# A change to a kernel

A Trainium2 kernel in raw Bass. Each change is traced through the code before it is run; then its result is given, and at the end why.

## The inputs

From the reference program:

~~~python
D_MODEL = 1024
BATCH = 1
SEQ = 2048
DEPTH = 1
DEC_BATCH = 8
DEC_SEQ = 1
PAST_LEN = 512
PAGE_SIZE = 128
D_MIX = D_MODEL
C_CONV = D_MIX // 2
N_HEADS = 8
HEAD_DIM = (D_MIX - C_CONV) // N_HEADS
N_KV_HEADS = 2
GROUP = N_HEADS // N_KV_HEADS
CONV_W = 31
N_IDX_HEADS = 4
IDX_DIM = 64
TOPK_MAX = 256
N_META = 16
NUM_BUCKETS = 32
MAX_DISTANCE = 128
Q_BLOCK = 128
EPS = 1e-6
LN_EPS = 1e-5
PROJ_SIZES = (C_CONV, C_CONV, C_CONV,
              N_HEADS * HEAD_DIM, N_KV_HEADS * HEAD_DIM,
              N_KV_HEADS * HEAD_DIM, N_HEADS * HEAD_DIM,
              N_IDX_HEADS * IDX_DIM, IDX_DIM, N_IDX_HEADS)
PROJ_SPLITS = tuple(int(s) for s in np.cumsum(PROJ_SIZES)[:-1])
D_IN = int(sum(PROJ_SIZES))
kernel_name = "hymba_conformer_dsa_decode_step"
_drawn_inputs = setup_inputs
def setup_inputs(seed: int = 0) -> dict:
    key = jax.random.key(seed)
    ks = jax.random.split(key, 17)
    n_pages = PAST_LEN // PAGE_SIZE
    n_pool = (DEC_BATCH * n_pages * 5) // 4
    nrm = jax.random.normal
    page_table = jax.random.permutation(ks[6], n_pool)[:DEC_BATCH * n_pages].reshape(DEC_BATCH, n_pages).astype(jnp.int32)
    return {
        "x_prompt": nrm(ks[0], (BATCH, SEQ, D_MODEL), jnp.float32),
        "x_sample": nrm(ks[1], (DEC_BATCH, DEC_SEQ, D_MODEL), jnp.float32),
        "cache_k": nrm(ks[2], (DEPTH, n_pool, PAGE_SIZE, N_KV_HEADS, HEAD_DIM), jnp.float32),
        "cache_v": nrm(ks[3], (DEPTH, n_pool, PAGE_SIZE, N_KV_HEADS, HEAD_DIM), jnp.float32),
        "cache_idx_k": nrm(ks[4], (DEPTH, n_pool, PAGE_SIZE, IDX_DIM), jnp.float32),
        "state_conv": 0.5 * nrm(ks[5], (DEPTH, DEC_BATCH, CONV_W - 1, C_CONV), jnp.float32),
        "page_table": page_table,
        "meta_tokens": nrm(ks[7], (N_META, D_MODEL), jnp.float32),
        "rel_bias": 0.5 * nrm(ks[8], (NUM_BUCKETS, N_HEADS), jnp.float32),
        "norm_g": 1.0 + 0.05 * nrm(ks[9], (DEPTH, D_MODEL), jnp.float32),
        "w_in": nrm(ks[10], (DEPTH, D_MODEL, D_IN), jnp.float32) * D_MODEL ** -0.5,
        "conv_w": nrm(ks[11], (DEPTH, CONV_W, C_CONV), jnp.float32) * CONV_W ** -0.5,
        "conv_b": 0.02 * nrm(ks[12], (DEPTH, C_CONV), jnp.float32),
        "conv_ln_g": 1.0 + 0.05 * nrm(ks[13], (DEPTH, C_CONV), jnp.float32),
        "conv_ln_b": 0.02 * nrm(ks[14], (DEPTH, C_CONV), jnp.float32),
        "w_out": nrm(ks[15], (DEPTH, D_MIX, D_MODEL), jnp.float32) * D_MIX ** -0.5,
        "final_norm_g": 1.0 + 0.05 * nrm(ks[16], (D_MODEL,), jnp.float32),
    }
def setup_inputs(seed=0):
    import zlib
    import numpy as np
    out = dict(_drawn_inputs(seed))
    spreads = {}
    factors = {'rel_bias': 3.731, 'conv_b': 5.936, 'conv_ln_g': 3.434, 'conv_ln_b': 8.0}
    for name, (base, spread) in spreads.items():
        noise = np.random.default_rng([zlib.crc32(name.encode()), seed]).standard_normal(out[name].shape)
        drawn = base * np.exp(spread * noise) if base else spread * noise
        out[name] = __import__('jax').numpy.asarray(drawn.astype(out[name].dtype))
    for name, factor in factors.items():
        out[name] = (out[name] * factor).astype(out[name].dtype)
    return out
~~~

## The kernel

This version passes the check below. Parts that the changes do not touch are left out, as marked.

~~~python
import concourse.bass as bass
from concourse import mybir
from contextlib import ExitStack
import math
import numpy as np
f32 = mybir.dt.float32
f32r = mybir.dt.float32r
bf16 = mybir.dt.bfloat16
i32 = mybir.dt.int32
ALU = mybir.AluOpType
ACT = mybir.ActivationFunctionType
AX = mybir.AxisListType
D = 1024
KC = D // 128
SEQ, META = 2048, 16
LP = SEQ + META
P = 128
NT = -(-LP // P)
LAST = NT - 1
LREM = LP - LAST * P
SROW, NS = 32, 8
C = 512
CC = C // 128
NH, HD, NKV, GRP = 8, 64, 2, 4
IH = 4
TAPS = 31
PAST, PAGE = 512, 128
NPAGE = PAST // PAGE
LS = PAST + 1
# ... lines 30 to 33 left out
NEG = -1.0e30
# ... lines 35 to 49 left out
BANDX = 384
# ... lines 51 to 99 left out
        self.jobs = jobs
# ... lines 101 to 107 left out
def load_weights(eng, t, mem, n):
    w3 = t.w_in[0].rearrange("(c p) n -> p c n", p=128)
    cols = chunk_columns(*CHUNKS[n // NCHUNK][n % NCHUNK])
    at = 0
    for a, k in cols:
        eng.dma_start(mem.wst[:, n % 2, :, at:at + k], w3[:, :, a:a + k]).then_inc(mem.w_ld[n % 2], 32 // len(cols))
# ... lines 114 to 123 left out
def project_norm_and_keys(nc, t, mem):
    jobs = [("xT", 0)]
# ... lines 126 to 135 left out
    with ExitStack() as ctx:
        sb = lambda n, s, d=f32: ctx.enter_context(nc.sbuf_tensor(n, s, d))
        sem = lambda n: ctx.enter_context(nc.semaphore(n))
# ... lines 139 to 159 left out
        pe_job, act_job, dve_job = sem("pe_job0"), sem("act_job0"), sem("dve_job0")
# ... lines 161 to 166 left out
        ikp = index_pages(mem)
# ... lines 168 to 176 left out
        def _(sp):
# ... lines 178 to 185 left out
            def write_natural(i):
                sp.wait_ge(nat_done, i + 1)
                n = natst[:, i % 2]
                for p0, rows, what in ([(0, P, "p")] if i < LAST else [(0, LREM, "p"), (SROW, NS, "s")]):
                    r = slice(i * P, i * P + rows)
# ... lines 191 to 193 left out
                    q = slice(p0, p0 + rows)
# ... lines 195 to 209 left out
            for i in range(NT + 1):
                if i < NT:
                    if i + XS < NT:
                        load_x(i + XS)
                    if i < HALF:
                        sp.wait_ge(dve_job, J.count(J.jobs.index(("xT", i)) + 1, ("xT", "ikT")))
                        sp.dma_start(t.d_xh[i], mem.xh[:, slot(i)].rearrange("p c t -> p (c t)").bitcast(f32)).then_inc(spill[i], 16)
                        sp.dma_start(t.d_xl[i], mem.xl[:, slot(i)].rearrange("p c t -> p (c t)").bitcast(f32)).then_inc(spill[i], 16)
                    if i < LAST:
                        for n in range(2 * i, 2 * i + 2):
                            mem.numbers.append(page_no(sp, ptab, n, t.cache_idx_k))
                            sp.dma_start(ikp[:, n, :], t.cache_idx_k[0, bass.ds(mem.numbers[n], 1)].rearrange("o s d -> (o s) d"))\
# ... lines 222 to 235 left out
            sp.wait_ge(pages_in, 16 * NS * NPAGE)
# ... lines 237 to 239 left out
        def _(pool):
            nc.gpsimd.memset(mhalf[:, :], -0.5).then_inc(pool_step, 1)
            for i in range(NT):
# ... lines 243 to 250 left out
                nc.gpsimd.tensor_scalar(ms[:, i:i + 1], ssq[:, i:i + 1], 1.0 / D, EPS, ALU.mult, ALU.add).then_inc(pool_step, 1)
# ... lines 252 to 254 left out
        def _(act):
# ... lines 256 to 263 left out
            nc.scalar.activation(wnh[:, :, :], wn[:, :, :], ACT.Copy).then_inc(w_hi, 1)
            for n, (kind, i) in enumerate(J.jobs):
# ... lines 266 to 269 left out
                if kind == "xT":
# ... lines 271 to 273 left out
                    nc.scalar.activation(mem.xh[:, slot(i)].rearrange("p c t -> p (c t)"), u, ACT.Copy).then_inc(act_job, 1)
                elif kind == "nat":
                    if i >= 2:
                        nat_written(act, i - 2)
                    nc.scalar.activation(natst[:, i % 2, 0:256], u[:, 0:256], ACT.Copy)
                    nc.scalar.activation(natst[:, i % 2, 256:384].rearrange("p (a d) -> p a d", a=2),
                                         u[:, 256:320].unsqueeze(1).to_broadcast([128, 2, 64]), ACT.Copy).then_inc(nat_done, 1)
                    nc.scalar.activation(mem.iw[:, i], u[:, 320:324], ACT.Copy, scale=float(IH) ** -0.5).then_inc(act_job, 1)
                elif kind == "bias":
                    nc.scalar.activation(rrow[:, :], u[0:NH, 0:BANDX], ACT.Copy).then_inc(act_job, 1)
                else:
                    nc.scalar.activation(mem.ikh[:, i * P:(i + 1) * P], u[:, 0:128], ACT.Copy).then_inc(act_job, 1)
        @block.vector
        def _(dve):
            def scale(i):
                dve.wait_ge(rstd_done, i + 1)
                if i >= 2:
                    dve.wait_ge(pe_job, J.jobs.index(("xT", i - 2)) + 1)
# ... lines 292 to 294 left out
            scale(0)
            for n, (kind, i) in enumerate(J.jobs):
                u = psum[:, n % 4]
                if kind == "xT":
                    if i + 1 < NT:
                        scale(i + 1)
                    dve.wait_ge(act_job, n + 1)
# ... lines 302 to 304 left out
                elif kind == "ikT":
                    dve.wait_ge(act_job, n + 1)
                    nc.vector.tensor_tensor(out=mem.ikl[:, i * P:(i + 1) * P], in0=u[:, 0:128],
                                            in1=mem.ikh[:, i * P:(i + 1) * P].bitcast(f32), op=ALU.subtract).then_inc(dve_job, 1)
        @block.tensor
        def _(pe):
            ident = part(mem.cst, "ident")
            for n, (kind, i) in enumerate(J.jobs):
                u = psum[:, n % 4]
                if n >= 4:
                    pe.wait_ge(act_job, n - 3)
                    if J.count(n - 3, ("xT", "ikT")):
                        pe.wait_ge(dve_job, J.count(n - 3, ("xT", "ikT")))
                if kind == "xT":
# ... lines 319 to 321 left out
                    for c in range(KC):
                        last = nc.tensor.transpose(u[:, c * P:(c + 1) * P], xs[:, i % 2, c * P:(c + 1) * P], ident)
                elif kind == "nat":
                    if i == 0:
                        pe.wait_ge(w_lo, 1)
                    pe.wait_ge(dve_job, J.count(J.jobs.index(("xT", i)) + 1, ("xT", "ikT")))
# ... lines 328 to 335 left out
                else:
                    pe.wait_ge(nat_done, i + 1)
                    last = nc.tensor.transpose(u[:, 0:128], natst[:, i % 2, 256:384], ident)
# ... lines 339 to 343 left out
CHUNKS = (INDEXER + OTHERS, OTHERS[:IQ_AT] + INDEXER + OTHERS[IQ_AT:])
NCHUNK = len(CHUNKS[0])
SCORE_AT = {(0, 0): 0, (0, 13): 1, (1, 6): 2}
GROUPS = [[16, 15, 14], [13, 12, 11, 10], [9, 8, 7, 6, 5, 4, 3, 2]]
GMAX = max(len(g) for g in GROUPS)
SCOLS = max(sum(width(i) for i in g) for g in GROUPS)
# ... lines 350 to 361 left out
def select_jobs():
    jobs, late = [], []
    def put_late():
        jobs.extend(late)
        late.clear()
    for h, blocks in enumerate(HALVES):
        for c, (name, j) in enumerate(CHUNKS[h]):
            if (h, c) in SCORE_AT:
# ... lines 370 to 380 stand in the diff
                    continue
                if b == 0 and (h, c) == KEYS_AT:
                    wide = [(g, n) for g in range(2) for n in range(NKV)]
                    jobs += [("kT", *x) for x in wide] + [("kD", *x) for x in wide] + [("kT", 2, 0)]
                if b == 0 and (h, c - 1) == KEYS_AT:
                    jobs.append(("kD", 2, 0))
                if not (name == "iq" and max(blocks[b]) < 2):
                    jobs.append(("proj", h, c, b))
# ... lines 389 to 393 left out
def project_and_select(nc, t, mem):
    jobs = select_jobs()
# ... lines 396 to 398 left out
    for n, j in enumerate(jobs):
        if j[0] == "proj":
# ... lines 401 to 404 left out
    with ExitStack() as ctx:
        sb = lambda n, s, d=f32: ctx.enter_context(nc.sbuf_tensor(n, s, d))
        sem = lambda n: ctx.enter_context(nc.semaphore(n))
# ... lines 408 to 415 left out
        sig = sb("sig", [128, 3, W3])
        ut = sb("ut", [128, 2, 2, 3, CB])
        r = mem.relu_stage
        kn = mem.uw[:, 2 * KC * P:2 * KC * P + NT * P].rearrange("p (i n d) -> p i n d", n=NKV, d=HD)
        kpage = key_pages(mem)
# ... lines 421 to 429 stand in the diff
        G3 = lambda n, *s, d=f32: sb(n, [128, *s], d)
        n_amax, n_lo, n_hi, n_T = G3("amax", GMAX), G3("lo", 2, GMAX), G3("hi", 2, GMAX), G3("T", 2, GMAX)
        n_kt, n_k4, n_slope, n_sum4 = G3("kt", GMAX), G3("k4", GMAX), G3("slope", GMAX), G3("sum4", GMAX)
        n_m8s = run[:, 0:GMAX * 32].rearrange("p (c o e) -> p c o e", o=4, e=8)
        n_m8, n_hot = G3("m8", GMAX, 8), G3("hot", GMAX, 8)
        n_gap, n_num, n_jj, n_jc, n_more = G3("gap", 2, GMAX), G3("num", GMAX), G3("jj", GMAX), G3("jc", GMAX), G3("more", GMAX)
        n_above, n_tie_room, n_tiny, n_zero = G3("above", GMAX), G3("tie_room", GMAX), G3("tiny", GMAX), G3("zero", GMAX)
        n_ge, n_lt, n_upd = G3("ge", GMAX, d=i32), G3("lt", GMAX, d=i32), G3("upd", GMAX, d=i32)
        n_gef, n_fall = G3("gef", GMAX), G3("fall", GMAX, d=i32)
        flag, flagT, flag1, flagi = G3("flag", 32), G3("flagT", 32), G3("flag1", 1), G3("flagi", 1, d=i32)
# ... lines 440 to 446 stand in the diff
        pe_job, act_job = sem("pe_job1"), sem("act_job1")
        staged, combined = sem("staged"), sem("combined")
        out_s = [sem(f"out_s{s}") for s in range(2)]
        added = sem("added")
        zero_pad, iks_done, we_done = sem("zero_pad"), sem("iks_done"), sem("we_done")
# ... lines 452 to 455 left out
        staged_jobs = [(n, *CHUNKS[j[1]][j[2]], j[1], j[3]) for n, j in enumerate(jobs) if j[0] == "proj"
# ... lines 457 to 480 left out
        def write_masks(eng, g):
            for k, i in enumerate(GROUPS[g]):
                eng.wait_ge(mask_ready, selected(g) + k + 1)
                eng.dma_start(t.d_mask[i, :, 0:width(i)], scores[:, score_col(g, k):].bitcast(bf16)[:, 0:width(i)])\
# ... lines 485 to 490 left out
        def _(sp):
# ... lines 492 to 494 left out
            def store_staged(m):
                job, kind, j, hh, b = staged_jobs[m]
                s0, k = slots(hh, b)
                cols = slice(s0 * P, (s0 + k) * P)
                tiles = HALVES[hh][b]
                tok = slice(tiles[0] * P, (tiles[-1] + 1) * P)
                s = m % 2
                if kind == "ua":
                    q, n_ut = ut_of[hh, j, b]
                    sp.wait_ge(act_job, act_no(n_ut))
# ... lines 505 to 508 left out
                if kind in ("iq", "q"):
                    if kind == "iq" and hh == 1 and j == 0 and b == 0:
                        sp.wait_ge(pe_job, max(x for x in score_jobs if jobs[x][1] in GROUPS[1]) + 1)
                    for part_no, src in enumerate((hst, lst)):
                        for side in range(2):
                            rows = slice(64 * side, 64 * side + 64)
                            to = slice(64 * part_no, 64 * part_no + 64)
                            if kind == "iq":
                                sp.dma_start(iqs[to, 2 * j + side, cols].bitcast(f32),
                                             src[rows, s, 0:k * P].bitcast(f32)).then_inc(out_s[s], 16)
                            else:
                                head = j + 4 * side
                                sp.dma_start(t.d_q[tiles[0]:tiles[-1] + 1, to, head, :].rearrange("i p t -> p i t"),
                                             src[rows, s, 0:k * P].bitcast(f32).rearrange("p (i t) -> p i t", t=P))\
# ... lines 523 to 538 left out
            for n, (h, c) in enumerate(uses):
# ... lines 540 to 545 left out
                if (h, c) in PAGES_AT:
                    part_no = PAGES_AT.index((h, c))
                    if part_no == 0:
                        sp.wait_ge(pe_job, jobs.index(("kT", 2, 0)) + 1)
                    if part_no >= 2:
                        sp.wait_ge(w_lo, len(uses) + part_no - 3)
                    m = NS * NPAGE // 4
# ... lines 553 to 571 left out
        def _(pool):
            def low(n):
                pool.wait_ge(w_hi, n + 1)
                nc.gpsimd.tensor_tensor(out=wl[:, n % 2], in0=wst[:, n % 2], in1=wh[:, n % 2].bitcast(f32),
                                        op=ALU.subtract).then_inc(w_lo, 1)
            low(0)
            nc.gpsimd.memset(iqpad[:, :], 0.0).then_inc(zero_pad, 1)
# ... lines 579 to 587 stand in the diff
                if n not in stage_no:
                    continue
                m = stage_no[n]
                _, kind, j, hh, b = staged_jobs[m]
                k = slots(hh, b)[1] * P
# ... lines 593 to 605 left out
        def _(act):
            def high(n):
# ... lines 608 to 610 left out
                nc.scalar.activation(wh[:, n % 2], wst[:, n % 2], ACT.Copy).then_inc(w_hi, 1)
            high(0)
            high(1)
            nc.scalar.activation(negative[:, :], part(mem.cst, "ident"), ACT.Copy, scale=-1.0).then_inc(negative_done, 1)
            masks_at = {min(n for n, j in enumerate(jobs) if j[0] == "score" and j[1] in GROUPS[g]): g - 1 for g in range(1, len(GROUPS))}
            rows_at = {jobs.index(("proj", 0, NCHUNK - 1, b)): b for b in range(len(HALVES[0]))}
            bias_rows_at = first[0, 4]
            for n, job in enumerate(jobs):
# ... lines 619 to 632 left out
                if job[0] == "proj":
# ... lines 634 to 636 left out
                    if kind == "ub":
                        if j or h:
                            made(act, max(m for m, s in enumerate(staged_jobs) if s[0] < n and s[1] == "ua"))
                        nc.scalar.activation(sig[:, b, 0:k], u[:, 0:k], ACT.Sigmoid).then_inc(act_job, 1)
# ... lines 641 to 644 left out
                        made(act, m - 2)
                        slot_free(act, m - 2)
                    if kind in ("iq", "q"):
                        if h == 0 and b == 0:
                            cols = u[:, 2 * P + SROW:2 * P + SROW + NS]
# ... lines 650 to 657 stand in the diff
                                    nc.scalar.activation(qpad[rows, j + 4 * side::NS * NH + NH], cols[rows],
                                                         ACT.Copy, scale=0.125).then_inc(qpad_done, 1)
                        nc.scalar.activation(fst[:, s, 0:k], u[:, 0:k], ACT.Copy, scale=0.125)
                        nc.scalar.activation(hst[:, s, 0:k], u[:, 0:k], ACT.Copy, scale=0.125).then_inc(staged, 1)
                    elif kind == "ua":
                        nc.scalar.activation(fst[:, s, 0:k], u[:, 0:k], ACT.Copy).then_inc(staged, 1)
                    else:
                        nc.scalar.activation(ust[:, s, 0:k], u[:, 0:k], ACT.Silu).then_inc(staged, 1)
                elif job[0] == "score":
# ... lines 667 to 669 left out
                    nc.scalar.activation(r[:, m % 2, 0:job[4]], u[:, 0:job[4]], ACT.Relu).then_inc(act_job, 1)
                elif job[0] == "uT":
# ... lines 672 to 677 left out
                    nc.scalar.activation(ut[:, q % 2, :, 0:k].rearrange("p e i c -> p i e c"),
                                         u[:, 0:k * P].rearrange("p (i e c) -> p i e c", e=2, c=CB), ACT.Copy).then_inc(act_job, 1)
                elif job[0] in ("kT", "kD"):
                    to = mem.kh if job[0] == "kT" else mem.kl
                    tok = slice(KEYS[job[1]][0] * P, width(KEYS[job[1]][-1]))
                    k = tok.stop - tok.start
                    if job[1] < 2:
                        nc.scalar.activation(to[:, job[2], tok], u[:, 0:k], ACT.Copy).then_inc(act_job, 1)
                    else:
                        nc.scalar.activation(to[:, :, tok], u[:, 0:NKV * k].rearrange("p (n t) -> p n t", t=k), ACT.Copy)\
                          .then_inc(act_job, 1)
# ... lines 689 to 695 stand in the diff
                    nc.scalar.activation(sscore[SROW:SROW + NS, :], u[SROW:SROW + NS, 0:LS], ACT.Copy).then_inc(act_job, 1)
            write_masks(act, len(GROUPS) - 1)
        @block.tensor
        def _(pe):
            ident = part(mem.cst, "ident")
            def arrived(n):
                if n in stage_no:
                    pe.wait_ge(staged, stage_no[n] + 1)
                else:
                    pe.wait_ge(act_job, act_no(n))
            for n, job in enumerate(jobs):
                u = psum[:, n % 4]
                if n >= 4:
                    arrived(n - 4)
                if job[0] == "proj":
                    _, h, c, b = job
                    w = uses.index((h, c))
# ... lines 713 to 722 left out
                elif job[0] == "score":
# ... lines 724 to 728 left out
                    for b0 in range(0, k, 512):
                        bn = min(512, k - b0)
                        nc.tensor.matmul(u[:, b0:b0 + bn], q, mem.ikh[:, a + b0:a + b0 + bn], start=True, stop=False)
                        last = nc.tensor.matmul(u[:, b0:b0 + bn], q, mem.ikl[:, a + b0:a + b0 + bn], start=False, stop=True)
                elif job[0] == "uT":
                    m = stage_of_u[job[1:]]
                    made(pe, m)
                    for e in range(slots(job[1], job[3])[1]):
                        last = nc.tensor.transpose(u[:, e * P:(e + 1) * P], ust[:, m % 2, e * P:(e + 1) * P], ident)
                elif job[0] == "kT":
# ... lines 739 to 742 left out
                    for head in heads:
                        for i in tiles:
                            k = P if i < LAST else LREM
                            for side in range(2):
                                last = nc.tensor.matmul(u[64 * side:64 * side + 64, at:at + k], kn[0:k, i, head], ident[0:k, 0:k],
                                                        start=(at % 512 == 0), stop=False, skip_group_check=True)
                            at += k
                elif job[0] == "kD":
                    pe.wait_ge(negative_done, 1)
                    tok = slice(KEYS[job[1]][0] * P, width(KEYS[job[1]][-1]))
                    k = tok.stop - tok.start
                    for a, b, keys in ([(x, x + 512, mem.kh[:, job[2], tok.start + x:tok.start + x + 512]) for x in (0, 512)] if job[1] < 2
                                       else [(n * k, n * k + k, mem.kh[:, n, tok]) for n in range(NKV)]):
                        last = nc.tensor.matmul(u[:, a:b], negative[:, :], keys, start=False, stop=True, skip_group_check=True)
                elif job[0] == "we":
                    pe.wait_ge(we_done, 1)
                    last = nc.tensor.matmul(u[0:NS * IH, 0:NS], we[SROW:SROW + NS, :], ident[SROW:SROW + NS, SROW:SROW + NS],
# ... lines 760 to 776 stand in the diff
                    last = nc.tensor.matmul(u[SROW:SROW + NS, PAST:LS], ws[:, :], srelu[:, PAST:LS], start=True, stop=True)
                last.then_inc(pe_job, 1)
        @block.vector
        def _(dve):
            V = nc.vector
            dr = V.drain
            TT = lambda out, a, b, op: V.tensor_tensor(out=out, in0=a, in1=b, op=op)
# ... lines 784 to 789 stand in the diff
            sw_job = jobs.index(("sw", 0))
            m = 0
            for gno, tiles in enumerate(GROUPS):
                G = len(tiles)
                amax, kt, k4, slope, sum4, num, jj, jc, more, above, tie_room, tiny, zero, ge, lt, upd, gef, fall, m8s, m8, hot = [
                    x[:, 0:G] for x in (n_amax, n_kt, n_k4, n_slope, n_sum4, n_num, n_jj, n_jc, n_more, n_above, n_tie_room,
# ... lines 796 to 800 left out
                sc = [scores[:, score_col(gno, c):score_col(gno, c) + width(i)] for c, i in enumerate(tiles)]
                for c, i in enumerate(tiles):
# ... lines 803 to 806 left out
                    for head in range(IH):
                        for a, n in pieces(i):
                            dve.wait_ge(act_job, act_no(score_jobs[m]))
# ... lines 810 to 815 left out
                            else:
                                V.scalar_tensor_tensor(o, r[:, m % 2, 0:n], w, o, ALU.mult, ALU.add).then_inc(added, 1)
# ... lines 818 to 823 left out
                for c, i in enumerate(tiles):
                    k = width(i) - i * P
                    o = sc[c][:, i * P:i * P + k]
                    TT(o, o, part(mem.cst, "causal")[:, 0:k], ALU.add)
                    if i == LAST:
                        dve.wait_ge(act_job, act_no(sw_job))
                        dr()
                        V.tensor_reduce(amax[own, c:c + 1], sscore[own, :], AX.X, ALU.max, apply_absolute_value=True)
                        V.memset(sc[c][own, :], NEG)
                        dr()
                        V.tensor_copy(sc[c][own, 0:LS], sscore[own, :])
                dr()
                V.tensor_scalar(hi[:, 0, :], amax[:, :], 1.0001, 1e-30, ALU.mult, ALU.add)
                V.memset(hi[:, 1, :], 0.0)
                V.memset(lo[:, 1, :], float(LP))
                V.tensor_scalar(k4[:, :], kt[:, :], -4.0, None, ALU.add)
# ... lines 840 to 844 left out
                V.tensor_reduce(sum4[:, :], m8s[:, :, :, 7], AX.X, ALU.add)
                V.tensor_reduce(slope[:, :], m8s[:, :, :, 3], AX.X, ALU.add)
                dr()
                TT(slope[:, :], slope[:, :], sum4[:, :], ALU.subtract)
# ... lines 849 to 851 left out
                def inside():
                    TT(gef[:, :], T[:, 0, :], lo[:, 0, :], ALU.is_le)
                    TT(num[:, :], T[:, 0, :], hi[:, 0, :], ALU.is_ge)
                    TT(jj[:, :], lo[:, 0, :], hi[:, 0, :], ALU.add)
                    dr()
                    TT(fall[:, :], gef[:, :], num[:, :], ALU.max)
# ... lines 858 to 861 left out
                def count(at, into):
                    for c, i in enumerate(tiles):
                        V.tensor_scalar(hit[:, 0:width(i)], sc[c], at[:, c:c + 1] if len(at.shape) == 2 else at[:, c], 0.0,
                                        ALU.is_ge, ALU.add, accum_out=into[:, c:c + 1])
                        dr()
                def narrow():
                    count(T[:, 0, :], T[:, 1, :])
                    TT(ge[:, :], T[:, 1, :], kt[:, :], ALU.is_ge)
                    TT(lt[:, :], T[:, 1, :], kt[:, :], ALU.is_lt)
# ... lines 871 to 876 left out
                V.tensor_scalar(gef[:, :], ge[:, :], 8.0, -4.0, ALU.mult, ALU.add)
                TT(num[:, :], T[:, 1, :], k4[:, :], ALU.subtract)
                dr()
                TT(num[:, :], num[:, :], gef[:, :], ALU.add)
                dr()
                TT(num[:, :], num[:, :], slope[:, :], ALU.mult)
                dr()
                TT(T[:, 0, :], T[:, 0, :], num[:, :], ALU.add)
# ... lines 885 to 887 left out
                def between():
                    TT(gap[:, :, :], lo[:, :, :], hi[:, :, :], ALU.subtract)
                    TT(num[:, :], lo[:, 1, :], k4[:, :], ALU.subtract)
# ... lines 891 to 895 left out
                    V.scalar_tensor_tensor(num[:, :], num[:, :], 0.125, gap[:, 0, :], ALU.add, ALU.mult)
                    dr()
                    TT(T[:, 0, :], lo[:, 0, :], num[:, :], ALU.subtract)
                    dr()
                    TT(T[:, 0, :], T[:, 0, :], hi[:, 0, :], ALU.min)
# ... lines 901 to 913 left out
                def eight_below():
                    for c, i in enumerate(tiles):
# ... lines 916 to 918 left out
                        TT(run[:, 0:width(i)], run[:, 0:width(i)], s, ALU.add)
# ... lines 920 to 922 left out
                    TT(jj[:, :], kt[:, :], hi[:, 1, :], ALU.subtract)
                    TT(num[:, :], lo[:, 0, :], m8[:, :, 7], ALU.is_ge)
# ... lines 925 to 927 left out
                    TT(more[:, :], more[:, :], num[:, :], ALU.is_gt)
# ... lines 929 to 943 left out
                V.tensor_scalar(jc[:, :], jj[:, :], 8.0, -1.0, ALU.min, ALU.add)
                dr()
                TT(hot[:, :, :], iota, B8(jc[:, :]), ALU.is_equal)
                dr()
                TT(hot[:, :, :], hot[:, :, :], m8[:, :, :], ALU.mult)
                dr()
                V.tensor_reduce(T[:, 0, :], hot[:, :, :], AX.X, ALU.add)
                dr()
                TT(hot[:, :, :], m8[:, :, :], B8(T[:, 0, :]), ALU.is_gt)
                dr()
                V.tensor_reduce(above[:, :], hot[:, :, :], AX.X, ALU.add)
                dr()
                TT(tie_room[:, :], jj[:, :], above[:, :], ALU.subtract)
                dr()
                for c, i in enumerate(tiles):
# ... lines 959 to 962 left out
                    V.tensor_tensor_scan(k, e, e, 0.0, ALU.add, ALU.max)
# ... lines 964 to 966 left out
                    V.scalar_tensor_tensor(scores[:, score_col(gno, c):].bitcast(bf16)[:, 0:w], s, T[:, 0, c:c + 1], k,
                                           ALU.is_gt, ALU.add).then_inc(mask_ready, 1)
# ... lines 969 to 980 left out
def attend_and_convolve(nc, t, mem):
# ... lines 982 to 997 left out
    ptjobs = [("page", 0), ("page", 1), ("own", 0)] + [("page", b) for b in range(2, NS)] + [("sT", 0), ("sP", 0)]
# ... lines 999 to 1013 left out
    with ExitStack() as ctx:
        sb = lambda n, s, d=f32: ctx.enter_context(nc.sbuf_tensor(n, s, d))
        sem = lambda n: ctx.enter_context(nc.semaphore(n))
# ... lines 1017 to 1036 left out
        bc = early[0:32, 0:LS]
        sS = early[0:NS * NH, LS:2 * LS]
        m16 = early[0:NS, 2 * LS:3 * LS]
        qp = early[:, 3 * LS:3 * LS + NS * NS * NH].rearrange("p (a b) -> p a b", a=NS)
        rel = sb("rel", [32, NH])
        relrep = sb("relrep", [32, NS, NH])
        own = early[0:NS, 3 * LS + NS * NS * NH:3 * LS + NS * NS * NH + 256]
        ownT = sb("ownT", [128, NS])
        flags_at = 3 * LS + NS * NS * NH + 256
# ... lines 1046 to 1103 left out
        def _(sp):
            sp.dma_start(qp[:, :, :].rearrange("p a b -> p (a b)"), t.d_qs).then_inc(s_in, 16)
            sp.dma_start(own[:, 0:128], t.nk_s[0, :, 0].rearrange("b n d -> b (n d)")).then_inc(s_in, 16)
            sp.dma_start(own[:, 128:256], t.nv_s[0, :, 0].rearrange("b n d -> b (n d)")).then_inc(s_in, 16)
            sp.dma_start(m16b[:, :], t.d_mask[LAST, SROW:SROW + NS, 0:LS]).then_inc(s_in, 16)
            sp.dma_start(bc[:, :], t.consts[0:32, NCONST + BANDX:NCONST + BANDX + LS]).then_inc(c_in, 16)
# ... lines 1110 to 1128 left out
            def load_windows(q):
                if q:
                    sp.wait_ge(pe_pt, last_conv(q - 1))
                else:
                    sp.wait_ge(uw_zero, 1)
                    sp.wait_ge(pe_pt, pt_no["page", NS - 1] + 1)
                main = WPT * LAST
                for r in range(2):
# ... lines 1137 to 1150 left out
                    sp.dma_start(uw[a1:a1 + 1, NWP:NW, :], t.d_un[b:b + 1, SROW:SROW + NS, NT, :]).then_inc(uw_in, 16)
# ... lines 1152 to 1161 left out
            sp.dma_start(flip[:, :, :].rearrange("p a b -> p (a b)"),
                         t.consts[:, NCONST + BANDX + LS:NCONST + BANDX + LS + 256]).then_inc(fc_in, 16)
# ... lines 1164 to 1186 left out
        def _(pool):
# ... lines 1188 to 1198 left out
            def band_mask(n):
# ... lines 1200 to 1211 left out
                if n == 0:
                    pool.wait_ge(b16_in, 16 * NH)
                    G.tensor_tensor(out=bm[:, s, 0, 0:k], in0=band16[:, :], in1=mask[:, s, a:a + k], op=ALU.add).then_inc(bm_ready, 1)
                    return
                G.tensor_tensor(out=bm[:, s, :, 0:k], in0=band[:, :, j0:j0 + k],
                                in1=mask[:, s, a:a + k].unsqueeze(1).to_broadcast([128, NH, k]), op=ALU.add).then_inc(bm_ready, 1)
# ... lines 1218 to 1246 left out
        def _(act):
            A = nc.scalar
            def evac(job, out, src):
                act.wait_ge(pe_pt, pt_no[job] + 1)
                A.activation(out, src, ACT.Copy).then_inc(act_pt, 1)
# ... lines 1252 to 1261 left out
            A.activation(relrep[:, :, :], rel[:, :].unsqueeze(1).to_broadcast([32, NS, NH]), ACT.Copy).then_inc(rel_done, 1)
            act.wait_ge(s_in, 64)
            A.activation(m16[:, :], m16b[:, :], ACT.Copy, scale=-NEG, bias=NEG).then_inc(m16_done, 1)
# ... lines 1265 to 1316 left out
        def _(dve):
            V = nc.vector
            dr = V.drain
            TT = lambda out, a, b, op: V.tensor_tensor(out=out, in0=a, in1=b, op=op)
            job = u_no["S", 0]
            dve.wait_ge(pe_u, job + 1)
            V.tensor_copy(sS[:, :], U[0:NS * NH, job % 2, 0:LS]).then_inc(dve_u, 1)
# ... lines 1324 to 1330 left out
            V.tensor_scalar(spick[:, :], part(mem.cst, "e8t")[0:NS * NH, 0:NS], sS[:, PAST:LS], None, ALU.mult).then_inc(spick_done, 1)
            V.memset(L[:, 0:2, LP:LW], 0.0).then_inc(pad_done, 1)
            def sample_out():
                dve.wait_ge(pe_pv, NS + 1)
                for side in range(2):
                    rows = slice(64 * side, 64 * side + 64)
# ... lines 1337 to 1339 left out
            def convolved(e, q, a, k):
# ... lines 1341 to 1344 left out
                TT(yc[:, :, c].rearrange("p n a -> p a n"), pt[:, 0:k * NW].rearrange("p (a n) -> p a n", n=NW),
                   cbt[:, c].unsqueeze(2).to_broadcast([128, k, NW]), ALU.add).then_inc(conv_out, 1)
            def sums(k):
                V.tensor_reduce(norm_flat(k, s1[:, k % 2]), norm_windows(k, yc), AX.X, ALU.add).then_inc(s1_done, 1)
            def subtract_mean(k):
                y, n = norm_windows(k, yc), norm_count(k)
                dve.wait_ge(act_pt, act_copies(("M", k)))
                TT(y, y, norm_flat(k, mean[:, k % 2]).unsqueeze(len(y.shape) - 1).to_broadcast(y.shape), ALU.subtract).then_inc(sub_done, 1)
            def square_sums(k):
                n = norm_count(k)
                dve.wait_ge(y2_done, k + 1)
                V.tensor_reduce(s2[:, k % 2, 0:n], y2[:, 0:n, :], AX.X, ALU.add).then_inc(s2_done, 1)
            def normalise(k):
                y = norm_windows(k, yc)
                dve.wait_ge(rs_done, k + 1)
                TT(y, y, norm_flat(k, rs[:, k % 2]).unsqueeze(len(y.shape) - 1).to_broadcast(y.shape), ALU.mult).then_inc(yn_done, 1)
# ... lines 1361 to 1384 left out
            for p, (i, j) in enumerate(pairs):
# ... lines 1386 to 1391 left out
                for side in range(sides(p)):
                    head, b = (j + 4 * side if p else 0), (2 * p + side) % 4
                    m = 0
                    for a, k in bank_pieces(i):
# ... lines 1396 to 1401 left out
                        for x0, x1, far in spans:
                            in1 = mask[:, s, x0:x1] if far is not None else bm[:, s, head, x0 - bs:x1 - bs]
                            last = V.tensor_tensor_reduce(out=L[:, b, x0:x1], in0=u[:, x0 - a:x1 - a], in1=in1,
                                                          scale=1.0, scalar=3 * NEG, op0=ALU.add, op1=ALU.max, accum_out=mx[:, b, m:m + 1])
# ... lines 1406 to 1438 left out
        def _(pe):
            ident = part(mem.cst, "ident")
# ... lines 1441 to 1460 left out
            def page(b):
# ... lines 1462 to 1468 left out
            T.transpose(take_pt(("own", 0))[:, 0:NS], own[:, 0:128], ident[0:NS, 0:NS]).then_inc(pe_pt, 1)
            for b in range(NS):
                pe.wait_ge(act_pt, act_copies(("page", b)))
                T.matmul(S[0:NS * NH, 0:PAST], qp[:, b, :], pts[:, b % 3, :], start=(b == 0), stop=False).then_inc(pe_pv, 1)
# ... lines 1473 to 1484 left out
            T.matmul(S[0:NS * NH, PAST:LS], rr, bc[:, PAST:LS], start=False, stop=True).then_inc(pe_u, 1)
# ... lines 1486 to 1512 left out
            def products(p, b, k):
# ... lines 1514 to 1516 left out
                for e in range(k):
                    rows = min(P, width(i) - (b + e) * P)
# ... lines 1519 to 1561 left out
            T.matmul(take_pt(("sP", 0))[0:NS, 0:NS * NH], spick[:, :], ident[0:64, 0:64], start=True, stop=True).then_inc(pe_pt, 1)
# ... lines 1563 to 1619 left out
def mix_out(nc, t, mem):
    order = [i for b in BLOCKS for i in b]
    NB = len(BLOCKS)
    with ExitStack() as ctx:
        sb = lambda n, s, d=f32: ctx.enter_context(nc.sbuf_tensor(n, s, d))
        sem = lambda n: ctx.enter_context(nc.semaphore(n))
# ... lines 1626 to 1664 left out
        def _(sp):
# ... lines 1666 to 1679 left out
            def load_x(n):
# ... lines 1681 to 1685 left out
                for p0, rows, what, r0 in tile_rows(i):
                    src = {"meta": t.meta_tokens, "x": t.x_prompt[0], "sample": t.x_sample[:, 0, :]}[what]
                    sp.dma_start(xr[p0:p0 + rows, n % 2, :], src[r0:r0 + rows, :]).then_inc(x_in[n % 2], 16)
# ... lines 1689 to 1706 left out
            sp.dma_start(t.nconv_s[0, :, TAPS - 2, :].rearrange("s (b c) -> s b c", c=CB),
                         t.d_un[:, SROW:SROW + NS, NT, :].rearrange("b s c -> s b c")).then_inc(uso_out, 16)
            for n, i in enumerate(order):
# ... lines 1710 to 1717 left out
                rows = [(META, P - META, "p", 0)] if i == 0 else \
# ... lines 1719 to 1731 left out
        def _(pool):
            G = nc.gpsimd
            G.memset(xr[:, 0, :], 0.0).then_inc(zeroed, 1)
            def attention_low(c):
                pool.wait_ge(w_hi, W_ORDER.index(c) + 1)
# ... lines 1737 to 1752 left out
        def _(act):
            A = nc.scalar
            def w_high(c):
                act.wait_ge(w_ld[c % CC], 16 * (NQ + 2))
                A.activation(wh[:, c, :], wst[:, c, :], ACT.Copy).then_inc(w_hi, 1)
# ... lines 1758 to 1763 left out
            def highs(n):
# ... lines 1765 to 1771 left out
                A.activation(fh[:, s, CC:KC], am[:, s], ACT.Copy).then_inc(hi_done, 1)
            def squares(n):
# ... lines 1774 to 1778 left out
                A.activation(ms[:, n:n + 1], ssq[:, n:n + 1], ACT.Sqrt, scale=1.0 / D, bias=eps6[:, :]).then_inc(rstd_done, 1)
# ... lines 1780 to 1801 left out
        def _(dve):
            V = nc.vector
            dr = V.drain
            TT = lambda out, a, b, op: V.tensor_tensor(out=out, in0=a, in1=b, op=op)
            V.memset(eps6[:, :], EPS).then_inc(eps_set, 1)
            n = 0
            def conv_low(c):
                dve.wait_ge(w_hi, W_ORDER.index(c) + 1)
                TT(wl[:, c, :], wst[:, c, :], wh[:, c, :].bitcast(f32), ALU.subtract).then_inc(conv_lo, 1)
# ... lines 1811 to 1820 left out
            for what, k in dve_schedule:
                if what == "tile":
# ... lines 1823 to 1827 left out
                    TT(res[:, s, :], O[:, s, :], xr[:, s, :], ALU.add).then_inc(res_done, 1)
# ... lines 1829 to 1834 left out
                TT(gc[:, k % 2, :, 0:w], y[:, k % 2, :, 0:w], gc[:, k % 2, :, 0:w], ALU.mult).then_inc(block_done, 1)
# ... lines 1836 to 1870 left out
        self.cst, self.iw, self.xh, self.xl, self.ikh, self.ikl = cst, iw, xh, xl, ikh, ikl
        self.scores, self.rrow = scores, rrow
def build(nc, t):
# ... lines 1874 to 1886 left out
    with ExitStack() as ctx:
        sb = lambda n, s, d=f32: ctx.enter_context(nc.sbuf_tensor(n, s, d))
        cst = sb("cst", [128, NCONST])
        lg, lb = sb("lg", [128, CC]), sb("lb", [128, CC])
        with ExitStack() as carry:
# ... lines 1892 to 1895 left out
            kept = dict(kh=keys, kl=iqs[:, :, :].rearrange("p h t -> p (h t)")[:, 0:NKV * NT * P].rearrange("p (n t) -> p n t", n=NKV),
                        uw=uw, ptab=sc("ptab", [1, NS * NPAGE], i32), pg_in=carry.enter_context(nc.semaphore("pg_in")), numbers=[])
            halves = lambda at: uw[:, at:at + 2 * KC * P].rearrange("p (s x) -> p s x", s=2)
            with ExitStack() as proj:
                sp = lambda n, s, d=f32: proj.enter_context(nc.sbuf_tensor(n, s, d))
                mem = OnChip(cst=cst, lg=lg, lb=lb, iw=sp("iw", [128, NT, IH]),
                             xh=sp("xh", [128, SLOTS, KC, P], f32r), xl=sp("xl", [128, SLOTS, KC, P], f32r),
                             ikh=keys[:, 0, :], ikl=keys[:, 1, :],
                             scores=sp("scores", [128, SCOLS]), rrow=sp("rrow", [NH, BANDX]),
                             wst=halves(0).rearrange("p s (c m) -> p s c m", m=P), relu_stage=halves(2 * KC * P), iqs=iqs,
                             w_ld=[proj.enter_context(nc.semaphore(f"w_ld{s}")) for s in range(2)], **kept)
# ... lines 1907 to 1962 left out
~~~

## The check

Each version is built for the chip and then run in the instruction-level simulator with its race detector on. The run must end, and the outputs must be finite and agree with the reference within bounds. A version can fail by a data race, a semaphore race, a deadlock, NaN or inf, wrong values, a read of memory that it has not written, or a refusal by the build. The simulator fills memory that was never written with NaN and refuses most reads of bytes that still belong to an earlier tile.

## Change 1, to the kernel above

~~~diff
--- before.py
+++ after.py
@@ -370,11 +370,11 @@
                 put_late()
                 g = SCORE_AT[h, c]
                 if g == 0:
-                    jobs += [("page", b) for b in range(NS // 2)] + [("proj", 0, 0, 0), ("proj", 0, 1, 0), ("we", 0)]
-                    jobs += [("page", b) for b in range(NS // 2, NS)]
+                    jobs += [("page", 0), ("proj", 0, 0, 0), ("proj", 0, 1, 0), ("we", 0)]
+                    jobs += [("page", e) for e in range(1, NS // 2)]
                 for k, i in enumerate(GROUPS[g]):
                     jobs += [("score", i, head, a, n) for head in range(IH) for a, n in pieces(i)]
-                    if (g, k) == (0, 0):
+                    if (g, k) == (0, 1):
                         jobs += [("ss", 0), ("sw", 0)]
             for b in range(len(blocks)):
                 if (h, b) == (0, 0) and c < 2:
@@ -421,9 +421,9 @@
         negative = sb("negative", [128, P], f32r)
         hit = sb("hit", [128, LP], bf16)
         run = sb("run", [128, LP])
-        iqpad = sb("iqpad", [64, NS * NS * IH])
+        iqpad = sb("iqpad", [128, NS // 2 * NS * IH])
         qpad = sb("qpad", [128, NS * NS * NH])
-        iks = sb("iks", [64, NS])
+        iks = sb("iks", [128, NS // 2])
         we = sb("we", [SROW + NS, NS * IH])
         ws = sb("ws", [NS * IH, NS])
         sscore = run[0:SROW + NS, 0:LS]
@@ -440,7 +440,7 @@
         psum = ctx.enter_context(nc.psum_tensor("psum1", [128, 4, UNIT], f32))
         scores = mem.scores
         ikp = index_pages(mem)
-        ikTs = scores[0:64, SCOLS - NS * PAST:].rearrange("p (b s) -> p b s", b=NS)
+        ikTs = scores[:, SCOLS - NS // 2 * PAST:].rearrange("p (b s) -> p b s", b=NS // 2)
         srelu = run[0:NS * IH, UNIT:UNIT + LS]
         x_ld = [sem(f"x_ld{s}") for s in range(HALF)]
         w_hi, w_lo = sem("w_hi1"), sem("w_lo1")
@@ -579,9 +579,6 @@
             nc.gpsimd.memset(qpad[:, :], 0.0).then_inc(zero_pad, 1)
             low(1)
             nc.gpsimd.memset(ut[:, :, :, :, :], 0.0).then_inc(ut_zero, 1)
-            own = slice(LAST * P + SROW, LAST * P + SROW + NS)
-            nc.gpsimd.tensor_tensor(out=iks[:, :], in0=mem.ikh[0:64, own].bitcast(f32), in1=mem.ikl[0:64, own].bitcast(f32),
-                                    op=ALU.add).then_inc(iks_done, 1)
             for n, job in enumerate(jobs):
                 if n in w_turn:
                     low(w_turn[n])
@@ -650,8 +647,9 @@
                             act.wait_ge(zero_pad, 2)
                             if kind == "iq":
                                 for side in range(2):
-                                    nc.scalar.activation(iqpad[:, 2 * j + side::NS * IH + IH], cols[64 * side:64 * side + 64],
-                                                         ACT.Copy, scale=0.125)
+                                    for half in range(2):
+                                        nc.scalar.activation(iqpad[64 * half:64 * half + 64, half * IH + 2 * j + side::NS * IH + 2 * IH],
+                                                             cols[64 * side:64 * side + 64, half::2], ACT.Copy, scale=0.125)
                             else:
                                 for side in range(2):
                                     rows = slice(64 * side, 64 * side + 64)
@@ -689,7 +687,7 @@
                 elif job[0] == "we":
                     nc.scalar.activation(ws[:, :], u[0:NS * IH, 0:NS], ACT.Copy).then_inc(act_job, 1)
                 elif job[0] == "page":
-                    nc.scalar.activation(ikTs[:, job[1]], u[0:64, 0:PAST], ACT.Copy).then_inc(act_job, 1)
+                    nc.scalar.activation(ikTs[:, job[1]], u[:, 0:PAST], ACT.Copy).then_inc(act_job, 1)
                 elif job[0] == "ss":
                     nc.scalar.activation(srelu, u[0:NS * IH, 0:LS], ACT.Relu).then_inc(act_job, 1)
                 elif job[0] == "sw":
@@ -760,17 +758,18 @@
                                             start=True, stop=True)
                 elif job[0] == "page":
                     for g in range(NPAGE):
-                        last = nc.tensor.matmul(u[0:64, g * PAGE:(g + 1) * PAGE], ikp[:, job[1] * NPAGE + g, :], ident,
-                                                start=True, stop=True)
+                        for side in range(2):
+                            last = nc.tensor.matmul(u[64 * side:64 * side + 64, g * PAGE:(g + 1) * PAGE],
+                                                    ikp[:, (2 * job[1] + side) * NPAGE + g, :], ident, start=True, stop=True)
                 elif job[0] == "ss":
-                    arrived(jobs.index(("page", NS - 1)))
-                    pe.wait_ge(iks_done, 1)
-                    for b in range(NS):
+                    arrived(jobs.index(("page", NS // 2 - 1)))
+                    pe.wait_ge(iks_done, 2)
+                    for b in range(NS // 2):
                         q = iqpad[:, b * NS * IH:(b + 1) * NS * IH]
-                        nc.tensor.matmul(u[0:NS * IH, 0:PAST], q, ikTs[:, b], start=(b == 0), stop=(b == NS - 1))
-                    for b in range(NS):
+                        nc.tensor.matmul(u[0:NS * IH, 0:PAST], q, ikTs[:, b], start=(b == 0), stop=(b == NS // 2 - 1))
+                    for b in range(NS // 2):
                         q = iqpad[:, b * NS * IH:(b + 1) * NS * IH]
-                        last = nc.tensor.matmul(u[0:NS * IH, PAST:LS], q, iks[:, b:b + 1], start=(b == 0), stop=(b == NS - 1))
+                        last = nc.tensor.matmul(u[0:NS * IH, PAST:LS], q, iks[:, b:b + 1], start=(b == 0), stop=(b == NS // 2 - 1))
                 elif job[0] == "sw":
                     arrived(n - 1)
                     nc.tensor.matmul(u[SROW:SROW + NS, 0:PAST], ws[:, :], srelu[:, 0:PAST], start=True, stop=True)
@@ -784,6 +783,11 @@
             own = slice(SROW, SROW + NS)
             TT(we[own, :].rearrange("p (b h) -> p b h", h=IH), part(mem.cst, "e4")[own].rearrange("p (b h) -> p b h", h=IH),
                mem.iw[own, LAST].unsqueeze(1).to_broadcast([NS, NS, IH]), ALU.mult).then_inc(we_done, 1)
+            new = slice(LAST * P + SROW, LAST * P + SROW + NS)
+            for side in range(2):
+                rows = slice(64 * side, 64 * side + 64)
+                TT(iks[rows, :], mem.ikh[rows, new][:, side::2].bitcast(f32), mem.ikl[rows, new][:, side::2].bitcast(f32),
+                   ALU.add).then_inc(iks_done, 1)
             V.memset(flag[:, :], 0.0)
             V.memset(n_tiny[:, :], TINY)
             V.memset(n_zero[:, :], 0.0)
~~~

### Trace

1. Hunks in order.
 - select_jobs: eight `page` jobs become four, in the order page 0, two projections, `we`, pages 1 to 3. `ss` and `sw` move from after tile k=0 to after k=1 of group 0.
 - SBUF: `iqpad` [64, 256] becomes [128, 128], `iks` [64, 8] becomes [128, 4].
 - `ikTs` moves from 64 partitions × 4096 columns of `scores` to 128 partitions × 2048 columns.
 - Pool: the `iks` add and its `iks_done` increment go.
 - ACT: the `iqpad` copies split over `half`; the page evacuation takes all 128 rows of `u`.
 - PE: `page` does two sides per g, `ss` runs four blocks and waits `iks_done` for 2.
 - DVE: two adds write `iks`, each incrementing `iks_done`.

2. Page jobs. For job e the matmul reads `ikp[:, (2 * job[1] + side) * NPAGE + g, :]`. At e=0 it reads pages 0..3 (side 0) and 4..7 (side 1); at e=1, pages 8..15; at e=3, pages 24..31. That is 32 pages, the count loaded by phase 1 (`NS * NPAGE`). Side s lands in rows 64s..64s+63 of `u`, columns 0..511, one bank. Each output column is written once per half by a `start=True` matmul. Can side 1's clear damage side 0? The Trainium skill's PSUM page says the clear covers only the quadrants written and only bits, not data, and nothing accumulates here. Different column tiles may use one bank at the same time on disjoint partitions, so there is no bank fault between the two PE writes.

3. Evacuation: `ikTs[:, job[1]]` from `u[:, 0:PAST]`, 128 rows of 512, all written in step 2. The increment sits on the last matmul (side 1, g=3), and PE matmuls complete in program order, so ACT's read follows them all. Reuse of `u` is held by `arrived(n - 4)`.

4. The overlay. Group widths, with width(i) = min(128(i+1), 2064) as the slices imply, are 2064+2048+1920 = 6032, 6400 for group 1 and 6656 for group 2, so SCOLS = 6656. `ikTs` now spans 6656−2048 = 4608..6656; before, 2560..6656. Does a score tile written before `ss` hit it? `score_col` is left out. The tiles share SCOLS columns, and tile 16 (2064 wide) had to stay clear of columns from 2560 up, so it starts at 496 or below. Packed from 0, tile 16 is 0..2064, tile 15 is 2064..4112 and tile 14 is 4112..6032. Only tile 14 overlaps, and its score jobs are listed after `ss`.
 Is DVE's write of tile 14 after PE's read in `ss`? DVE does `dve.wait_ge(act_job, act_no(score_jobs[m]))`; that ACT copy is behind ACT's `ss` evacuation on a strict FIFO, which needs PE's `ss` complete. Closed. This also explains k=1: tile 15 no longer touches the overlay.

5. Does the page evacuation overwrite pages not yet read? `index_pages` is left out. `ikp` holds 32 pages of 64 columns on 128 partitions, 2048 columns. The new column range lies inside the old one, but rows 64..127 there are new. Pages over those columns would also have occupied rows 0..63, where the old copies ran while later pages were still unread. No printed line puts a reader there.

6. `iqpad`. Destination columns are `half * IH + 2 * j + side` with step NS*IH + 2*IH = 40. For j=0, side=0, half=0: 0, 40, 80, 120. For j=1, side=1, half=1: 7, 47, 87, 127, still below 128. Always four. The source `half::2` of eight columns gives sequences half, half+2, half+4, half+6, also four. Column 40e + 4·half + head is block e, position 4(2e+half)+head, hence sequence 2e+half: the (sequence, head) order of M=32. The rest is zeroed by Pool's memset of all 128 partitions, and ACT waits `zero_pad` at 2 first. The partition starts are 0 or 64 on each side, four combinations; each instruction keeps 64 rows, and the source is PSUM f32.

7. `ss`. Block b multiplies 128 rows of `iqpad` with `ikTs[:, b]`. Column 4(2b)+h has values only in rows 0..63, which hold sequence 2b; column 4(2b+1)+h only in rows 64..127, sequence 2b+1. Other columns add zero. At b=0 columns 0..7 fill; at b=3, columns 24..31. `start=(b == 0)` and `stop` at 3 bound the group; column 512 forms a second group in the next bank, so its `start` clears nothing of the first.
 Are the `iqpad` writes complete? They carry no increment, but `arrived(jobs.index(("page", NS // 2 - 1)))` waits for ACT's page 3 copy, later on the FIFO than both index projections, which stand at jobs 1 and 2.

8. `iks`. DVE reads rows 64..127 of `ikh` and `ikl` too. Who wrote those? Phase 1 copies the key twice, `u[:, 256:320].unsqueeze(1).to_broadcast([128, 2, 64])`, transposes all 128 columns, and writes `mem.ikh[:, ...]` and `mem.ikl[:, ...]` on all partitions. Rows 64..127 therefore duplicate the key. `new` is columns 2080..2087; `side::2` gives four: 0,2,4,6 or 1,3,5,7, matching the rows of step 7. Both inputs and the output start in one quadrant, so the Vector hang condition is not met. Each add covers its own half of `iks`, so all bytes are written before the wait.

9. Semaphore `iks_done`: two DVE increments, wait 2, so both are needed. The removed Pool increment leaves no third source in the printed lines. `ikh` shares `keys` with `kh`, written later by ACT's `kT` copies; those follow `ss` in the job order, and `ss` waited on the reads. The bitcast keeps four-byte elements, so the stride of 2 survives it.

10. Timing of `sw`. DVE waits `act_no(sw_job)` in its third loop, after all three tiles' adds. `sw` stands before tile 14's jobs, and neither it nor `ss` waits on DVE's third loop, so no cycle arises. `sscore` (columns 0..512 of `run`) and `srelu` (from UNIT) are read before `m8s` takes columns 0..127, since that printed use follows the copy. Lines 818 to 823 are left out. `arrived(n - 1)` for `sw` still names `ss`, adjacent in the list, and `ws` was copied earlier on the ACT FIFO.

11. Names. The printed index calls use `("page", NS // 2 - 1)`, present once in the list. DVE's `own` is not rebound; the new slice is `new`. `iqpad` and `iks` shrink per partition, so space is not at issue.

12. The riskiest access is the wider `ikTs` under `scores` with `ss` delayed past tile 15. It closes through 4112 ≤ 4608 and the `act_no(score_jobs[m])` wait for tile 14. Row and column pairing of pages, queries and own keys agrees. What remains is in `score_col`, `index_pages` and unprinted references to page jobs. The forecast is a pass.

Verdict before the run: it passes the check (chance of passing: 88 in 100).

### Result

The version passed the check. It also gave the right result on a Trainium2 chip.

## Why change 1 passed

A near version failed with a data race:

~~~text
RaceCondition: Serialization hazard (Pool instruction with Q7 core 4 reading SBUF partitions 64-79 then Pool instruction with Q7 core 0 reading SBUF partitions 64-79): the earlier instruction is Pool instruction #46 and engine Pool is only synchronized with Pool instructions through #42 when the current instruction issues; two Q7 cores both reading, or both writing, the same 16 SBUF partitions at the same time can corrupt data and hang the Pool engine (seen on trn2 hardware). Make the Pool engine wait for the earlier instruction's completion before it issues the current one.
Earlier instruction:
[cut]
~~~

From that version to this one:

~~~diff
--- before.py
+++ after.py
@@ -580,9 +580,4 @@
             low(1)
             nc.gpsimd.memset(ut[:, :, :, :, :], 0.0).then_inc(ut_zero, 1)
-            own = slice(LAST * P + SROW, LAST * P + SROW + NS)
-            for side in range(2):
-                rows = slice(64 * side, 64 * side + 64)
-                nc.gpsimd.tensor_tensor(out=iks[rows, :], in0=mem.ikh[rows, own][:, side::2].bitcast(f32),
-                                        in1=mem.ikl[rows, own][:, side::2].bitcast(f32), op=ALU.add).then_inc(iks_done, 1)
             for n, job in enumerate(jobs):
                 if n in w_turn:
@@ -789,4 +784,9 @@
             TT(we[own, :].rearrange("p (b h) -> p b h", h=IH), part(mem.cst, "e4")[own].rearrange("p (b h) -> p b h", h=IH),
                mem.iw[own, LAST].unsqueeze(1).to_broadcast([NS, NS, IH]), ALU.mult).then_inc(we_done, 1)
+            new = slice(LAST * P + SROW, LAST * P + SROW + NS)
+            for side in range(2):
+                rows = slice(64 * side, 64 * side + 64)
+                TT(iks[rows, :], mem.ikh[rows, new][:, side::2].bitcast(f32), mem.ikl[rows, new][:, side::2].bitcast(f32),
+                   ALU.add).then_inc(iks_done, 1)
             V.memset(flag[:, :], 0.0)
             V.memset(n_tiny[:, :], TINY)
~~~

The riskiest place is the own-key sum, which now needs two halves: rows 0..63 and rows 64..127 of `iks`. The near version did both on Pool, as `nc.gpsimd.tensor_tensor(out=iks[rows, :], ...)`.

By the settled rule, Q7 cores are counted from the operand's start partition. The add with `rows` at 64 therefore gives partitions 64-79 to core 0, which fits the message. An earlier Pool read starting at partition 0 gives them to core 4. The message names it only as #46. The likely instruction is `low(1)`, which reads `wst` and `wh`; the memset between reads nothing, and the side-0 add stops at partition 63. Pool was synchronized only through #42, so nothing made it wait. The deciding rule is the message's: two cores reading the same 16 partitions together is a hazard.

The passing version removes those Pool adds and runs `TT(iks[rows, :], ...)` on the Vector engine, which has no such core map. Both inputs and the output start in one quadrant, so the Trainium skill's VectorE hang condition is not met. `pe.wait_ge(iks_done, 2)` needs both increments before the matmul reads `iks`. The earlier kernel's Pool add covered only `iks[:, :]` from partition 0, so its cores kept their usual partitions. The near version on a chip: not run.

The trace in hindsight. Step 8 carried the right point: the halves of `iks` are summed by legal Vector adds, with step 9's wait for 2. No step asked why the add left Pool, so the core hazard was never named.

Step 10 is false in "`m8s` takes columns 0..127": `GMAX` is 8, so `run[:, 0:GMAX * 32]` is columns 0..255, of which group 0 uses 0..95. The order it argues is unaffected.

Step 4 rested on the left-out `score_col`, step 5 on the left-out `index_pages`, and step 9's `kT` order on the unprinted `KEYS_AT`. The simulator run reported no fault at these places, and the chip run gave the right result.

To carry over. When a Pool compute instruction is split into halves starting at different partitions, map its Q7 cores from each operand's start partition and check for a completion wait after earlier Pool instructions on those partitions.
